# Scratch row for the second mean square in the fused pair of RMS norms between the two blocks

A Trainium2 kernel in raw Bass, reviewed for correctness before it was run.

## The reference

~~~python
import jax, jax.numpy as jnp
from jax import lax
import numpy as np
import math
D_MODEL = 1024
BATCH = 1
SEQ = 256
DEPTH = 2
CHUNK = 64
EPS = 1e-6
HEAD_DIM = 64
ATTN_WIDTH = D_MODEL // 2
ATTN_HEADS = ATTN_WIDTH // HEAD_DIM
ROPE_DIM = HEAD_DIM // 4
ROPE_THETA = 500000.0
IDX_HEADS = 4
IDX_DIM = 64
IDX_SCALE = (IDX_DIM ** -0.5) * (IDX_HEADS ** -0.5)
TOPK_MAX = 256
QBLOCK = 64
CONV_WIDTH = D_MODEL // 2
CONV_GROUPS = 8
CONV_K = 3
N_BRANCH = 2
MLP_HIDDEN = 4 * D_MODEL
PROJ_SIZES = (ATTN_WIDTH, ATTN_WIDTH, ATTN_WIDTH, IDX_HEADS * IDX_DIM, IDX_DIM, IDX_HEADS,
              CONV_WIDTH, CONV_WIDTH, CONV_WIDTH, N_BRANCH * D_MODEL)
IN_COLS = sum(PROJ_SIZES)
def rmsnorm(x, g):
    xf = x.astype(jnp.float32)
    y = xf * lax.rsqrt(jnp.mean(xf * xf, axis=-1, keepdims=True) + EPS)
    return (y * g.astype(jnp.float32)).astype(x.dtype)
def rope_tables(T):
    inv = 1.0 / (ROPE_THETA ** (jnp.arange(0, ROPE_DIM, 2, dtype=jnp.float32) / ROPE_DIM))
    ang = jnp.arange(T, dtype=jnp.float32)[:, None] * inv[None, :]
    return jnp.cos(ang), jnp.sin(ang)
def apply_partial_rope(x, cos, sin):
    half = ROPE_DIM // 2
    xr = x[..., :ROPE_DIM].astype(jnp.float32)
    x1, x2 = xr[..., :half], xr[..., half:]
    c = cos[None, :, None, :]
    s = sin[None, :, None, :]
    rot = jnp.concatenate([x1 * c - x2 * s, x2 * c + x1 * s], axis=-1)
    return jnp.concatenate([rot.astype(x.dtype), x[..., ROPE_DIM:]], axis=-1)
def dsa_attention(q, k, v, iq, ik, iw):
    B, T, H, Dh = q.shape
    topk = min(TOPK_MAX, T // 4)
    nblk = T // QBLOCK
    key_pos = jnp.arange(T)
    scale = Dh ** -0.5
    ikf = ik.astype(jnp.float32)
    def block(i):
        t0 = i * QBLOCK
        qb = lax.dynamic_slice_in_dim(q, t0, QBLOCK, axis=1)
        iqb = lax.dynamic_slice_in_dim(iq, t0, QBLOCK, axis=1).astype(jnp.float32)
        iwb = lax.dynamic_slice_in_dim(iw, t0, QBLOCK, axis=1).astype(jnp.float32)
        tpos = t0 + jnp.arange(QBLOCK)
        limit = (tpos // CHUNK + 1) * CHUNK
        admissible = key_pos[None, :] < limit[:, None]
        logits = jnp.einsum('bthd,bsd->bths', iqb, ikf)
        score = jnp.einsum('bths,bth->bts', jax.nn.relu(logits), iwb) * IDX_SCALE
        score = jnp.where(admissible[None], score, -jnp.inf)
        _, idx = lax.top_k(score, topk)
        valid = idx < limit[None, :, None]
        kg = jax.vmap(lambda kk, ii: kk[ii])(k, idx)
        vg = jax.vmap(lambda vv, ii: vv[ii])(v, idx)
        s = jnp.einsum('bthd,btkhd->bthk', qb, kg).astype(jnp.float32) * scale
        s = jnp.where(valid[:, :, None, :], s, -jnp.inf)
        p = jax.nn.softmax(s, axis=-1).astype(v.dtype)
        return jnp.einsum('bthk,btkhd->bthd', p, vg)
    out = lax.map(block, jnp.arange(nblk))
    return out.transpose(1, 0, 2, 3, 4).reshape(B, T, H * Dh)
def short_conv(xc, conv_w):
    T = xc.shape[1]
    xp = jnp.pad(xc, ((0, 0), (CONV_K - 1, 0), (0, 0)))
    out = xp[:, 0:T] * conv_w[0]
    for j in range(1, CONV_K):
        out = out + xp[:, j:j + T] * conv_w[j]
    return out
def first_inputs(seed: int = 0) -> dict:
    key = jax.random.key(seed)
    ks = jax.random.split(key, 12)
    f32 = jnp.float32
    x = jax.random.normal(ks[0], (BATCH, SEQ, D_MODEL), f32)
    norm_mix = 1.0 + 0.02 * jax.random.normal(ks[1], (DEPTH, D_MODEL), f32)
    w_in = jax.random.normal(ks[2], (DEPTH, D_MODEL, IN_COLS), f32) * D_MODEL ** -0.5
    conv_w = jax.random.normal(ks[3], (DEPTH, CONV_K, CONV_WIDTH), f32) * CONV_K ** -0.5
    w_attn_out = jax.random.normal(ks[4], (DEPTH, ATTN_WIDTH, D_MODEL), f32) * ATTN_WIDTH ** -0.5
    w_conv_out = jax.random.normal(ks[5], (DEPTH, CONV_WIDTH, D_MODEL), f32) * CONV_WIDTH ** -0.5
    w_mix_out = jax.random.normal(ks[6], (DEPTH, D_MODEL, D_MODEL), f32) * D_MODEL ** -0.5
    norm_mlp = 1.0 + 0.02 * jax.random.normal(ks[7], (DEPTH, D_MODEL), f32)
    w_mlp_up = jax.random.normal(ks[8], (DEPTH, D_MODEL, MLP_HIDDEN), f32) * D_MODEL ** -0.5
    w_mlp_down = jax.random.normal(ks[9], (DEPTH, MLP_HIDDEN, D_MODEL), f32) * MLP_HIDDEN ** -0.5
    norm_final = 1.0 + 0.02 * jax.random.normal(ks[10], (D_MODEL,), f32)
    return {"x": x, "norm_mix": norm_mix, "w_in": w_in, "conv_w": conv_w,
            "w_attn_out": w_attn_out, "w_conv_out": w_conv_out, "w_mix_out": w_mix_out,
            "norm_mlp": norm_mlp, "w_mlp_up": w_mlp_up, "w_mlp_down": w_mlp_down,
            "norm_final": norm_final}
def first_block(x, norm_mix, w_in, conv_w, w_attn_out, w_conv_out, w_mix_out,
              norm_mlp, w_mlp_up, w_mlp_down, norm_final):
    B, T, D = x.shape
    cos, sin = rope_tables(T)
    offsets = np.cumsum(PROJ_SIZES)[:-1].tolist()
    for l in range(DEPTH):
        u = rmsnorm(x, norm_mix[l])
        proj = u @ w_in[l]
        q, k, v, iq, ik, iw, cB, cC, ch, g = jnp.split(proj, offsets, axis=-1)
        q = apply_partial_rope(q.reshape(B, T, ATTN_HEADS, HEAD_DIM), cos, sin)
        k = apply_partial_rope(k.reshape(B, T, ATTN_HEADS, HEAD_DIM), cos, sin)
        v = v.reshape(B, T, ATTN_HEADS, HEAD_DIM)
        iq = apply_partial_rope(iq.reshape(B, T, IDX_HEADS, IDX_DIM), cos, sin)
        ik = apply_partial_rope(ik[:, :, None, :], cos, sin)[:, :, 0, :]
        y_attn = dsa_attention(q, k, v, iq, ik, iw) @ w_attn_out[l]
        y_conv = (cB * short_conv(cC * ch, conv_w[l])) @ w_conv_out[l]
        gates = jax.nn.sigmoid(g.reshape(B, T, N_BRANCH, D))
        merged = gates[:, :, 0] * y_attn + gates[:, :, 1] * y_conv
        x = x + merged @ w_mix_out[l]
        u = rmsnorm(x, norm_mlp[l])
        x = x + jnp.square(jax.nn.relu(u @ w_mlp_up[l])) @ w_mlp_down[l]
    return rmsnorm(x, norm_final)
DEPTH_2 = 1
N_HEADS_A = 8
N_KV_A = 2
GROUP_A = N_HEADS_A // N_KV_A
N_HEADS_B = 8
WINDOW = 128
WIN_BLOCK = 128
T5_BUCKETS = 32
T5_MAX_DIST = 128
GRID_W = 64
NA_ROWS = 8
NA_COLS = 16
PEER_HEADS = 8
PEER_KEYS = 128
N_EXPERTS = PEER_KEYS * PEER_KEYS
PEER_QDIM = 256
PEER_HALF = PEER_QDIM // 2
PEER_TOPK = 16
PEER_CHUNK = 128
NEG = -1e30
W_QA = N_HEADS_A * HEAD_DIM
W_KVA = N_KV_A * HEAD_DIM
W_B = N_HEADS_B * HEAD_DIM
D_MIX = W_QA + W_B
D_IN = W_QA + 2 * W_KVA + 3 * W_B
IN_SPLITS = [W_QA, W_QA + W_KVA, W_QA + 2 * W_KVA, W_QA + 2 * W_KVA + W_B, W_QA + 2 * W_KVA + 2 * W_B]
def rms_norm(x, g):
    xf = x.astype(jnp.float32)
    y = xf * lax.rsqrt(jnp.mean(xf * xf, axis=-1, keepdims=True) + EPS)
    return (y * g.astype(jnp.float32)).astype(x.dtype)
def modulate(h, shift, scale):
    return h * (1.0 + scale[:, None, :]) + shift[:, None, :]
def t5_bucket(rel):
    half = T5_BUCKETS // 2
    max_exact = half // 2
    ret = jnp.where(rel > 0, half, 0)
    n = jnp.abs(rel)
    nf = jnp.maximum(n, 1).astype(jnp.float32)
    large = max_exact + (jnp.log(nf / max_exact) / math.log(T5_MAX_DIST / max_exact)
                         * (half - max_exact)).astype(jnp.int32)
    large = jnp.minimum(large, half - 1)
    return ret + jnp.where(n < max_exact, n, large)
def windowed_gqa(q, k, v, sink, t5_table):
    B, S = q.shape[0], q.shape[1]
    nb = S // WIN_BLOCK
    span = WIN_BLOCK + 2 * WINDOW
    pad = ((0, 0), (WINDOW, WINDOW), (0, 0), (0, 0))
    k_pad = jnp.pad(k, pad)
    v_pad = jnp.pad(v, pad)
    i = jnp.arange(WIN_BLOCK)[:, None]
    j = jnp.arange(span)[None, :]
    rel = j - WINDOW - i
    band = jnp.abs(rel) <= WINDOW
    bias = t5_table[t5_bucket(rel)].transpose(2, 0, 1).astype(jnp.float32)
    scale = HEAD_DIM ** -0.5
    sink_f = sink.astype(jnp.float32)
    def block(b):
        qb = lax.dynamic_slice_in_dim(q, b * WIN_BLOCK, WIN_BLOCK, axis=1)
        qb = qb.reshape(B, WIN_BLOCK, N_KV_A, GROUP_A, HEAD_DIM)
        kb = lax.dynamic_slice_in_dim(k_pad, b * WIN_BLOCK, span, axis=1)
        vb = lax.dynamic_slice_in_dim(v_pad, b * WIN_BLOCK, span, axis=1)
        s = jnp.einsum('bqgrd,bkgd->bgrqk', qb, kb).astype(jnp.float32)
        s = s.reshape(B, N_HEADS_A, WIN_BLOCK, span) * scale + bias
        kpos = b * WIN_BLOCK - WINDOW + jnp.arange(span)
        valid = band & ((kpos >= 0) & (kpos < S))[None, :]
        s = jnp.where(valid, s, NEG)
        sink_col = jnp.broadcast_to(sink_f[None, :, None, None], (B, N_HEADS_A, WIN_BLOCK, 1))
        p = jax.nn.softmax(jnp.concatenate([s, sink_col], axis=-1), axis=-1)[..., :span]
        p = p.astype(v.dtype).reshape(B, N_KV_A, GROUP_A, WIN_BLOCK, span)
        o = jnp.einsum('bgrqk,bkgd->bqgrd', p, vb)
        return o.reshape(B, WIN_BLOCK, N_HEADS_A * HEAD_DIM)
    out = lax.map(block, jnp.arange(nb))
    return out.transpose(1, 0, 2, 3).reshape(B, S, N_HEADS_A * HEAD_DIM)
def neighbourhood_attention(q, k, v, rpb):
    B, S = q.shape[0], q.shape[1]
    rows = S // GRID_W
    kr = min(NA_ROWS, rows)
    q_g = q.reshape(B, rows, GRID_W, N_HEADS_B, HEAD_DIM)
    k_g = k.reshape(B, rows, GRID_W, N_HEADS_B, HEAD_DIM)
    v_g = v.reshape(B, rows, GRID_W, N_HEADS_B, HEAD_DIM)
    cols = jnp.arange(GRID_W)
    col_start = jnp.clip(cols - NA_COLS // 2, 0, GRID_W - NA_COLS)
    col_idx = col_start[:, None] + jnp.arange(NA_COLS)[None, :]
    col_off = col_idx - cols[:, None] + (NA_COLS - 1)
    scale = HEAD_DIM ** -0.5
    rpb_f = rpb.astype(jnp.float32)
    def row_block(r):
        rs = jnp.clip(r - kr // 2, 0, rows - kr)
        q_r = lax.dynamic_index_in_dim(q_g, r, axis=1, keepdims=False)
        k_band = lax.dynamic_slice_in_dim(k_g, rs, kr, axis=1)
        v_band = lax.dynamic_slice_in_dim(v_g, rs, kr, axis=1)
        k_win = k_band[:, :, col_idx]
        v_win = v_band[:, :, col_idx]
        s = jnp.einsum('bchd,bkcwhd->bhckw', q_r, k_win).astype(jnp.float32) * scale
        row_off = rs + jnp.arange(kr) - r + (NA_ROWS - 1)
        bias = rpb_f[:, row_off[None, :, None], col_off[:, None, :]]
        s = (s + bias[None]).reshape(B, N_HEADS_B, GRID_W, kr * NA_COLS)
        p = jax.nn.softmax(s, axis=-1).reshape(B, N_HEADS_B, GRID_W, kr, NA_COLS).astype(v.dtype)
        return jnp.einsum('bhckw,bkcwhd->bchd', p, v_win)
    out = lax.map(row_block, jnp.arange(rows))
    return out.transpose(1, 0, 2, 3, 4).reshape(B, S, N_HEADS_B * HEAD_DIM)
def peer(h, w_query, sub_keys, u_experts, v_experts):
    B, S, D = h.shape
    tokens = h.reshape(B * S // PEER_CHUNK, PEER_CHUNK, D)
    def chunk(xc):
        qh = (xc @ w_query).reshape(PEER_CHUNK, PEER_HEADS, PEER_QDIM)
        s1 = jnp.einsum('thd,hnd->thn', qh[..., :PEER_HALF], sub_keys[:, 0]).astype(jnp.float32)
        s2 = jnp.einsum('thd,hnd->thn', qh[..., PEER_HALF:], sub_keys[:, 1]).astype(jnp.float32)
        v1, i1 = lax.top_k(s1, PEER_TOPK)
        v2, i2 = lax.top_k(s2, PEER_TOPK)
        cand = (v1[..., :, None] + v2[..., None, :]).reshape(PEER_CHUNK, PEER_HEADS, PEER_TOPK * PEER_TOPK)
        vs, ci = lax.top_k(cand, PEER_TOPK)
        e1 = jnp.take_along_axis(i1, ci // PEER_TOPK, axis=-1)
        e2 = jnp.take_along_axis(i2, ci % PEER_TOPK, axis=-1)
        idx = e1 * PEER_KEYS + e2
        g = jax.nn.softmax(vs, axis=-1)
        u_sel = u_experts[idx]
        v_sel = v_experts[idx]
        z = jnp.einsum('td,thkd->thk', xc, u_sel)
        a = (jax.nn.gelu(z.astype(jnp.float32)) * g).astype(xc.dtype)
        return jnp.einsum('thk,thkd->td', a, v_sel)
    out = lax.map(chunk, tokens)
    return out.reshape(B, S, D)
def second_inputs(seed: int = 0) -> dict:
    key = jax.random.key(seed)
    ks = jax.random.split(key, 20)
    f32 = jnp.float32
    D = D_MODEL
    nrm = lambda k, shape, s: jax.random.normal(k, shape, f32) * s
    return {
        "x": nrm(ks[0], (BATCH, SEQ, D), 1.0),
        "c": nrm(ks[1], (BATCH, D), 1.0),
        "w_ada": nrm(ks[2], (DEPTH_2, D, 6 * D), 0.5 * D ** -0.5),
        "b_ada": nrm(ks[3], (DEPTH_2, 6 * D), 0.02),
        "norm1_g": 1.0 + nrm(ks[4], (DEPTH_2, D), 0.02),
        "w_in": nrm(ks[5], (DEPTH_2, D, D_IN), D ** -0.5),
        "sink_a": nrm(ks[6], (DEPTH_2, N_HEADS_A), 0.5),
        "t5_table": nrm(ks[7], (T5_BUCKETS, N_HEADS_A), 0.3),
        "rpb_b": nrm(ks[8], (DEPTH_2, N_HEADS_B, 2 * NA_ROWS - 1, 2 * NA_COLS - 1), 0.3),
        "out_norm_a": 1.0 + nrm(ks[9], (DEPTH_2, W_QA), 0.02),
        "out_norm_b": 1.0 + nrm(ks[10], (DEPTH_2, W_B), 0.02),
        "w_out": nrm(ks[11], (DEPTH_2, D_MIX, D), D_MIX ** -0.5),
        "norm2_g": 1.0 + nrm(ks[12], (DEPTH_2, D), 0.02),
        "w_query": nrm(ks[13], (DEPTH_2, D, PEER_HEADS * PEER_QDIM), D ** -0.5),
        "sub_keys": nrm(ks[14], (DEPTH_2, PEER_HEADS, 2, PEER_KEYS, PEER_HALF), PEER_HALF ** -0.5),
        "u_experts": nrm(ks[15], (DEPTH_2, N_EXPERTS, D), D ** -0.5),
        "v_experts": nrm(ks[16], (DEPTH_2, N_EXPERTS, D), 1.0),
        "final_g": 1.0 + nrm(ks[17], (D,), 0.02),
    }
def second_block(x, c, w_ada, b_ada, norm1_g, w_in, sink_a, t5_table, rpb_b, out_norm_a, out_norm_b,
              w_out, norm2_g, w_query, sub_keys, u_experts, v_experts, final_g):
    B, S, D = x.shape
    c_act = jax.nn.silu(c)
    for layer in range(DEPTH_2):
        ada = c_act @ w_ada[layer] + b_ada[layer]
        shift1, scale1, gate1, shift2, scale2, gate2 = jnp.split(ada, 6, axis=-1)
        h = modulate(rms_norm(x, norm1_g[layer]), shift1, scale1)
        proj = h @ w_in[layer]
        qa, ka, va, qb, kb, vb = jnp.split(proj, IN_SPLITS, axis=-1)
        o_a = windowed_gqa(qa.reshape(B, S, N_HEADS_A, HEAD_DIM),
                           ka.reshape(B, S, N_KV_A, HEAD_DIM),
                           va.reshape(B, S, N_KV_A, HEAD_DIM),
                           sink_a[layer], t5_table)
        o_b = neighbourhood_attention(qb.reshape(B, S, N_HEADS_B, HEAD_DIM),
                                      kb.reshape(B, S, N_HEADS_B, HEAD_DIM),
                                      vb.reshape(B, S, N_HEADS_B, HEAD_DIM),
                                      rpb_b[layer])
        mixed = jnp.concatenate([rms_norm(o_a, out_norm_a[layer]),
                                 rms_norm(o_b, out_norm_b[layer])], axis=-1)
        x = x + gate1[:, None, :] * (mixed @ w_out[layer])
        h2 = modulate(rms_norm(x, norm2_g[layer]), shift2, scale2)
        x = x + gate2[:, None, :] * peer(h2, w_query[layer], sub_keys[layer],
                                          u_experts[layer], v_experts[layer])
    return rms_norm(x, final_g)
def setup_inputs(seed=0):
    out = dict(first_inputs(seed))
    for name, value in second_inputs(seed + 1).items():
        if name != "x":
            out[name + "_2"] = value
    return out
def reference(
    x, norm_mix, w_in, conv_w, w_attn_out, w_conv_out, w_mix_out, norm_mlp, w_mlp_up,
    w_mlp_down, norm_final, c_2, w_ada_2, b_ada_2, norm1_g_2, w_in_2, sink_a_2, t5_table_2,
    rpb_b_2, out_norm_a_2, out_norm_b_2, w_out_2, norm2_g_2, w_query_2, sub_keys_2, u_experts_2,
    v_experts_2, final_g_2,
):
    x = first_block(
        x, norm_mix, w_in, conv_w, w_attn_out, w_conv_out, w_mix_out, norm_mlp, w_mlp_up,
        w_mlp_down, norm_final,
    )
    return second_block(
        x, c_2, w_ada_2, b_ada_2, norm1_g_2, w_in_2, sink_a_2, t5_table_2, rpb_b_2,
        out_norm_a_2, out_norm_b_2, w_out_2, norm2_g_2, w_query_2, sub_keys_2, u_experts_2,
        v_experts_2, final_g_2,
    )
_drawn_inputs = setup_inputs
def setup_inputs(seed=0):
    import zlib
    import numpy as np
    out = dict(_drawn_inputs(seed))
    spreads = {}
    factors = {'norm1_g_2': 4.387,
     'sink_a_2': 64.0,
     'out_norm_a_2': 58.667,
     'out_norm_b_2': 51.328,
     'final_g_2': 23.235,
     'norm2_g_2': 13.419}
    for name, (base, spread) in spreads.items():
        noise = np.random.default_rng([zlib.crc32(name.encode()), seed]).standard_normal(out[name].shape)
        drawn = base * np.exp(spread * noise) if base else spread * noise
        out[name] = __import__('jax').numpy.asarray(drawn.astype(out[name].dtype))
    for name, factor in factors.items():
        out[name] = (out[name] * factor).astype(out[name].dtype)
    return out
~~~

## The kernel before

This version failed with a data race:

~~~text
RaceCondition: Single-core race (core 0)
WRITE(st) without proper synchronization with prior op READ(st) which is DVE instruction #860, but this WRITE is only synchronized with DVE instructions through #859.
Prior Instruction I-7701 : DVE TensorScalarPtr wait:S[s_ve]>=359 out=[dt.float32@st2_set+2:[[12, 128], [1, 2]]] in=[dt.float32@st_set:[[20, 128], [1, 2]], 0.0009765625, 0.000001] op0=AluOpType.mult reverse0=False op1=AluOpType.add reverse1=False apply_transpose=False is_tensor_scalar_addr=False is_scalar_tensor_tensor=False is_tensor_tensor_scan=False negate_second_output=False  update:S[s_ve]++1
Current Instruction I-7703 : DVE TensorScalarPtr wait:S[s_ve]>=360 out=[dt.float32@st_set:[[20, 128], [1, 2]]] in=[dt.float32@st_set+18:[[20, 128], [1, 2]], 0.0009765625] op0=AluOpType.mult reverse0=False op1=AluOpType.bypass reverse1=False apply_transpose=False is_tensor_scalar_addr=False is_scalar_tensor_tensor=False is_tensor_tensor_scan=False negate_second_output=False  update:S[s_ve]++1
~~~

Parts that the change does not touch are left out, as marked.

~~~python
import numpy as np
from contextlib import ExitStack
import concourse.bass as bass
from concourse import mybir
F32 = mybir.dt.float32
F32R = mybir.dt.float32r
U32 = mybir.dt.uint32
ALU = mybir.AluOpType
ACT = mybir.ActivationFunctionType
AX = mybir.AxisListType
ENG = mybir.EngineType
P = 128
T, D = 256, 1024
NT, KD = T // P, D // P
LAYERS = 2
H, DH = 8, 64
W = H * DH
KW = W // P
IH = 4
TOPK = T // 4
CHUNK = 64
TAPS = 3
HID = 4 * D
KH = HID // P
ROPE, ROPE_THETA = DH // 4, 500000.0
EPS = 1e-6
WINDOW, T5_BUCKETS, T5_MAX = 128, 32, 128
GRID_W, NA_ROWS, NA_COLS = 64, 8, 16
ROWS = T // GRID_W
PH, PK, PT = 8, 128, 16
BIAS_W = T + P
T5_W = BIAS_W + P
NA_DR = 2 * ROWS - 1
ROOT_GUESS = float(0x5F3759DF)
BIG = 1e30
OUT_OF_BLOCK = -3.0e38
TAKEN = -3.4e38
PIECE = 1024
RING = 4
AHEAD = 3
N_LAYER = 60 + 2 * KH
ADA_GROUPS = 6
ADA_RING = 4
ADA_PER_LAYER = ADA_GROUPS // LAYERS
N_MIXER2 = 18 + KD
N_QUERY = 2 * PH
N_PIECES = LAYERS * N_LAYER + N_MIXER2 + N_QUERY + 2 * PK
SEL_PIECES = 8
FIRST = PH * SEL_PIECES + RING
# ... lines 50 to 72 left out
def build(nc, stream, x_in, gains1, gains2, gain_cols, conv_w, w_ada, b_ada, c_cols, kept_in, rope_in, na_mask_in,
          t5_in, t5_hot, rpb_pad, sinks, sub_keys, gain_out, out):
    ctx = ExitStack()
    with ctx:
        def sb(c, name, shape, dt=F32):
            return c.enter_context(nc.sbuf_tensor(name, shape, dt))
        def sem(name):
            return ctx.enter_context(nc.semaphore(name))
        t5_dram = nc.dram_tensor("t5_by_distance", [1, H * T5_W], F32, kind="Internal").ap()
        t5_rows = nc.dram_tensor("t5_rows", [P, H * T5_W], F32, kind="Internal").ap()
        rpb_rows = nc.dram_tensor("rpb_rows", [GRID_W, H * NA_DR * P], F32, kind="Internal").ap()
        x_dram = nc.dram_tensor("x_parked", [NT, P, D], F32, kind="Internal").ap()
        ada_dram = nc.dram_tensor("ada_rows", [ADA_GROUPS, D], F32, kind="Internal").ap()
# ... lines 86 to 93 left out
        ident, iota, iota16 = kept[:, 0:P], kept[:, P:2 * P], kept[:, 2 * P:2 * P + PT]
        st = sb(ctx, "st", [P, 10, NT])
        c_col, c_tmp = sb(ctx, "c_col", [P, KD]), sb(ctx, "c_tmp", [P, 2, KD])
        one, one_r = sb(ctx, "one", [P, 1]), sb(ctx, "one_r", [P, 1], F32R)
        c_col = c_col[:, :]
        bank = [ctx.enter_context(nc.psum_tensor(f"bank{i}", [P, 512], F32)) for i in range(8)]
# ... lines 100 to 132 left out
        PE = Line(nc.tensor, sem("s_pe"))
        AC = Line(nc.scalar, sem("s_ac"))
        VE = Line(nc.vector, sem("s_ve"))
        lines = (PE, AC, VE)
        compute = bass.OrderedEngineSet([ENG.PE, ENG.Activation, ENG.DVE])
        V, S, M, G = nc.vector, nc.scalar, nc.tensor, nc.gpsimd
# ... lines 139 to 207 left out
        def inverse_root(ss, width, n):
            v = ss[:, 1, 0:n]
            m = VE.go(ss_marks, V.tensor_scalar, v, ss[:, 0, 0:n], 1.0 / width, EPS, ALU.mult, ALU.add)
            return root(ss, n, m)
        def root(ss, n, m):
# ... lines 213 to 222 left out
        def row_scales(x, junk, marks):
            for tt in range(NT):
                for n in range(2):
                    cols = slice(n * 512, (n + 1) * 512)
                    m = AC.go((marks[tt][n],), S.activation, junk[:, tt, cols], x[:, tt, cols],
                              ACT.Square, accum_out=st[:, 5 + n, tt:tt + 1])
                yield
            m = VE.go((m,), V.tensor_tensor, st[:, 0, :], st[:, 5, :], st[:, 6, :], ALU.add)
            ss_marks[:] = [m]
            scales[:] = [inverse_root(st, D, NT)]
            yield
        def norm_to_u(x, xn, gain, marks, shift=None):
            yield from row_scales(x, xn, marks)
            yield from scaled_to_u(x, xn, gain, shift)
        def scaled_to_u(x, xn, gain, shift=None):
            r = scales[0]
            for tt in range(NT):
                for g in range(KD // 4):
                    cols = slice(g * 512, (g + 1) * 512)
                    m = VE.go((r,), V.scalar_tensor_tensor, xn[:, tt, cols], x[:, tt, cols],
                              st[:, 3, tt:tt + 1], gain[:, cols], ALU.mult, ALU.mult)
                    if shift is not None:
                        m = VE.go((m,), V.tensor_tensor, xn[:, tt, cols], xn[:, tt, cols],
# ... lines 246 to 280 left out
        SAME_GROUP = [slice(h, h + 2) for h in range(0, H, 2)]
        SAME_PARITY = [slice(h, h + 3, 2) for h in (0, 1, 4, 5)]
# ... lines 283 to 479 left out
        for layer in range(LAYERS):
# ... lines 481 to 483 left out
            U = (u_hi, u_lo)
# ... lines 485 to 711 left out
                    nc.tensor.wait_ge(s_act, (tile - 2) * 3 + 1)
                m = piece_b([bank[4 + q][:, 0:T]], *U)
                nc.scalar.wait_ge(*m)
                if not first:
                    nc.scalar.wait_ge(s_act, (tile - 2) * 3 + 3)
                nc.scalar.activation(relu[:, q, :], bank[4 + q][:, 0:T], ACT.Relu).then_inc(s_relu, 1)
                nc.vector.wait_ge(s_relu, tile + 1)
                nc.vector.tensor_tensor(relu[:, q, :], relu[:, q, :], bank[4 + q][:, 0:T],
                                        ALU.mult).then_inc(s_act, 1)
                nc.vector.wait_ge(s_act, tile * 3 + 1)
                if not first:
                    nc.vector.wait_ge(s_used, m[1] + 1)
                nc.vector.tensor_copy(a_hi[:, q, :], relu[:, q, :]).then_inc(s_act, 1)
                nc.vector.wait_ge(s_act, tile * 3 + 2)
                nc.vector.tensor_tensor(a_lo[:, q, :], relu[:, q, :], a_hi[:, q, :].bitcast(F32),
                                        ALU.subtract).then_inc(s_act, 1)
            def down(q, tile, first, last):
                nc.tensor.wait_ge(s_act, tile * 3 + 3)
                s = next_piece()
                for tt in range(NT):
                    for n in range(2):
                        i = mm3(acc[tt][n], a_hi[:, q, tt * P:(tt + 1) * P],
                                a_lo[:, q, tt * P:(tt + 1) * P], w_hi[:, s, n * 512:(n + 1) * 512],
                                w_lo[:, s, n * 512:(n + 1) * 512], first, last)
                        if last:
                            bank_marks[tt][n] = PE.done(i) if tt + n < NT else None
                m = used(i)
                if last:
                    bank_marks[NT - 1][1] = m
                return m
            def ada_piece(g, k):
                n = layer * (ADA_PER_LAYER * KD) + g * KD + k
                nc.vector.wait_ge(s_wada[k % ADA_RING],
                                  layer * (16 * ADA_PER_LAYER * KD // ADA_RING)
                                  + g * (16 * KD // ADA_RING) + 16 * (k // ADA_RING + 1))
                if k == 0:
                    nc.vector.wait_ge(s_bada, layer * (16 * ADA_PER_LAYER) + 16 * ADA_PER_LAYER)
                else:
                    nc.vector.wait_ge(s_ada, n)
                total = ada_acc[:, bass.ds(g, 1), :].rearrange("p a n -> p (a n)")
                nc.vector.scalar_tensor_tensor(total, ada_raw[:, k % ADA_RING, :], c_act[:, k:k + 1], total,
                                               ALU.mult, ALU.add).then_inc(s_ada, 1)
            def ada_split(g):
                n = layer * ADA_PER_LAYER + g
                total = ada_acc[:, bass.ds(g, 1), :].rearrange("p a n -> p (a n)")
                nc.scalar.wait_ge(s_ada, n * KD + KD)
                nc.scalar.activation(ada_hi, total, ACT.Copy).then_inc(s_ahi, 1)
                nc.vector.wait_ge(s_ahi, n + 1)
                nc.vector.tensor_tensor(ada_lo, total, ada_hi.bitcast(F32), ALU.subtract).then_inc(s_alo, 1)
            def ada_sum(g):
                n = layer * ADA_PER_LAYER + g
                ones = one_r[:, 0:1].to_broadcast([P, P])
                nc.tensor.wait_ge(s_alo, n + 1)
                for half in range(2):
                    cols = slice(half * 512, (half + 1) * 512)
                    M.matmul(bank[6 + half][:, :], ones, ada_hi[:, cols], start=True, stop=False,
                             skip_group_check=True)
                    i = M.matmul(bank[6 + half][:, :], ones, ada_lo[:, cols], start=False, stop=True,
                                 skip_group_check=True)
                i.then_inc(s_asum, 1)
                nc.scalar.wait_ge(s_asum, n + 1)
                nc.scalar.wait_ge(s_free, n + 1)
                for half in range(2):
                    i = nc.scalar.activation(ada_row[:, half * 512:(half + 1) * 512], bank[6 + half][0:1, :],
                                             ACT.Copy)
                i.then_inc(s_row, 1)
            tile0 = layer * KH
            up(0, tile0 + 0, True)
            up(1, tile0 + 1, True)
            for q in range(2):
                up(q, tile0 + 2 + q)
                down(q, tile0 + q, q == 0, False)
            base = at["piece"]
            quads = at["quads"]
            with nc.Fori(0, ADA_PER_LAYER, engines=compute) as g:
                at["quads"], at["piece"] = quads + g * (2 * KD // RING), base
                for k in range(KD):
                    up(k % 2, tile0 + g * KD + (4 + k))
                    if k < KD - 1:
                        ada_piece(g, k)
                    down(k % 2, tile0 + g * KD + (2 + k), False, False)
                    if k == KD - 2:
                        ada_piece(g, KD - 1)
                        ada_split(g)
                ada_sum(g)
            at["quads"], at["piece"] = quads, base + ADA_PER_LAYER * KD * 2
            for n in range(ADA_PER_LAYER * KD, KH - 4):
                up(n % 2, tile0 + 4 + n)
                down(n % 2, tile0 + 2 + n, False, False)
            for q in range(2):
                m = down(q, tile0 + KH - 2 + q, False, q == 1)
            for b in (4, 5):
                free[b] = ((s_act, (layer + 1) * KH * 3),)
            for b in (6, 7):
                free[b] = ((s_row, (layer + 1) * ADA_PER_LAYER),)
            m = add_to_x(x)
            if layer < LAYERS - 1:
                run(row_scales(x, xn, m))
            nc.scalar.wait_ge(s_free, (layer + 1) * ADA_PER_LAYER + 1)
            assert at["piece"] == (layer + 1) * N_LAYER
        ph1a.close()
        ph1b = ph1.enter_context(ExitStack())
        gains_b = sb(ph1b, "gains_b", [P, 2, D])
        gate1 = sb(ph1b, "gate1", [P, D])
        gcol = sb(ph1b, "gcol", [P, 2, KD])
        acol = sb(ph1b, "acol", [P, 4, KD])
        st2, sst = sb(ph1b, "st2", [P, 6, NT]), sb(ph1b, "sst", [P, 2, 6, NT])
        mx_hi, mx_lo = sb(ph1b, "mx_hi", [P, KD, T], F32R), sb(ph1b, "mx_lo", [P, KD, T], F32R)
        p2 = sb(ph1b, "p2", [P, H, T])
        ob_sb = sb(ph1b, "ob_sb", [P, NT, W])
        bias_a, bias_b = sb(ph1b, "bias_a", [P, H, BIAS_W]), sb(ph1b, "bias_b", [P, H, BIAS_W])
        na_mask = sb(ph1b, "na_mask", [P, GRID_W])
        sink = sb(ph1b, "sink", [P, H])
        rows2 = sb(ph1b, "rows2", [P, 5, H])
        kaT, vaT = sb(ph1b, "kaT", [P, T]), sb(ph1b, "vaT", [P, T])
        va = sb(ph1b, "va", [P, NT, P])
        qbT = sb(ph1b, "qbT", [P, KW, T])
        hT = sb(ph1b, "hT", [P, 4, T])
        og, junk = sb(ph1b, "og", [P, 2, W]), sb(ph1b, "junk", [P, 2, W])
        G.wait_ge(s_naw, 16 * 8)
        G.wait_ge(s_t5r, 16 * 8)
        start_ada(LAYERS - 1)
        G.dma_start(gains_b[:, :, :], gains2.partition_broadcast(P)).then_inc(s_gain2, 16)
        G.dma_start(gcol[:, :, :], gain_cols).then_inc(s_gain2, 16)
        row = H * NA_DR * P
        def load_bias_b(half, h):
            G.dma_start(
                bias_b[half * GRID_W:(half + 1) * GRID_W, h, :].rearrange("p (q c) -> p q c", c=GRID_W),
                bass.AP(tensor=rpb_rows.tensor, offset=(h * NA_DR + 1 - half) * P + GRID_W - 1,
                        ap=[[row - 1, GRID_W], [P, BIAS_W // GRID_W], [1, GRID_W]])).then_inc(s_na, 16)
        def load_column(j, g, done):
            G.dma_start(acol[:, j, :], ada_dram[g:g + 1, :].rearrange("a (k p) -> p (a k)", p=P),
                        allow_slow_non_contiguous=True).then_inc(done, 16)
        for j in range(2):
            load_column(j, j, s_ada1)
        for n in range(ADA_PER_LAYER * KD):
            load_ada(LAYERS - 1, n)
            if n == 6:
                G.dma_start(bias_a[:, :, :], bass.AP(tensor=t5_rows.tensor, offset=P - 1,
                                                     ap=[[H * T5_W - 1, P], [T5_W, H], [1, BIAS_W]])
                            ).then_inc(s_t5b, 16)
                G.dma_start(na_mask[:, :], na_mask_in).then_inc(s_na, 16)
                G.dma_start(sink[:, :], sinks.partition_broadcast(P)).then_inc(s_sink, 16)
            if n >= 8:
                load_bias_b((n - 8) // H, (n - 8) % H)
            if n % KD == 3 and n > KD:
                store_ada((LAYERS - 1) * ADA_PER_LAYER + n // KD - 1)
        store_ada(ADA_GROUPS - 1)
        G.dma_start(gate1[:, :], ada_dram[2:3, :].partition_broadcast(P).rearrange(
            "p a n -> p (a n)")).then_inc(s_ada2, 16)
        for j, g in ((2, 3), (3, 4)):
            load_column(j, g, s_ada2)
        ada_norm1, ada_rest = (s_ada1, 16 * 2), (s_ada2, 16 * 3)
        got = {}
        space_lo = space[:, 0:2, :]
        space_hi = space[:, 2:4, :]
        def column_scale(j, side):
            return VE.go((side, (s_gain2, 32)), V.scalar_tensor_tensor, acol[:, 2 * j + 1, :],
                         acol[:, 2 * j + 1, :], 1.0, gcol[:, j, :], ALU.add, ALU.mult)
        def modulated_to_u(src, marks, scaled, j):
            ready, late = [], []
            VE.wait(scaled)
            def lower_tile(k, m, m1):
                ready.append((m1, VE.go((m, m1), V.tensor_tensor, u_lo[:, k, :], hT[:, k % 4, :],
                                        u_hi[:, k, :].bitcast(F32), ALU.subtract)))
            for g in range(KD // 2):
                b = (6, 7, 0, 1)[g]
                i = transposes(b, [src[:, tt, k * P:(k + 1) * P] for k in (2 * g, 2 * g + 1) for tt in range(NT)],
                               marks)
                for e in range(2):
                    k = 2 * g + e
                    m = VE.go((i, *(ready[k - 4] if k >= 4 else ())), V.tensor_scalar, hT[:, k % 4, :],
                              bank[b][:, e * T:(e + 1) * T], acol[:, 2 * j + 1, k:k + 1],
                              acol[:, 2 * j, k:k + 1], ALU.mult, ALU.add)
                    m1 = AC.go((m,), S.activation, u_hi[:, k, :], hT[:, k % 4, :], ACT.Copy)
                    late.append((k, m, m1))
                    if len(late) > 1:
                        lower_tile(*late.pop(0))
                free[b] = (m,)
            lower_tile(*late.pop(0))
            return ready
        def squares(src, junk, row, marks, tt):
            for n in range(2):
                cols = slice(n * 512, (n + 1) * 512)
                m = AC.go((marks[tt][n],), S.activation, junk[:, tt, cols], src[:, tt, cols], ACT.Square,
                          accum_out=st[:, row + n, tt:tt + 1])
            return m
        x_marks = m
        scaled = column_scale(0, ada_norm1)
        g_marks = [[None, None], [None, None]]
        for tt in range(NT):
            for n in range(2):
                cols = slice(n * 512, (n + 1) * 512)
                g_marks[tt][n] = VE.go((x_marks[tt][n], (s_gain2, 32)), V.tensor_tensor, xn[:, tt, cols],
                                       x[:, tt, cols], gains_b[:, 0, cols], ALU.mult)
            m = squares(x, space_lo, 5, x_marks, tt)
            m = squares(xn, space_hi, 7, g_marks, tt)
        m1 = VE.go((m,), V.tensor_tensor, st[:, 0, :], st[:, 5, :], st[:, 6, :], ALU.add)
        m = VE.go((m,), V.tensor_tensor, st[:, 9, :], st[:, 7, :], st[:, 8, :], ALU.add)
        m1 = VE.go((m1,), V.tensor_scalar, st2[:, 1, :], st[:, 0, :], 1.0 / D, EPS, ALU.mult, ALU.add)
        m = VE.go((m,), V.tensor_scalar, st[:, 0, :], st[:, 9, :], 1.0 / D, None, ALU.mult)
        m = VE.go((m, m1), V.scalar_tensor_tensor, st[:, 1, :], st2[:, 1, :], EPS, st[:, 0, :],
                  ALU.mult, ALU.add)
        both = root(st, NT, m)
        for tt in range(NT):
            m = VE.go((both, *g_marks[tt]), V.tensor_scalar, xn[:, tt, :], xn[:, tt, :],
                      st[:, 3, tt:tt + 1], None, ALU.mult)
        h_ready = modulated_to_u(xn, (m,), scaled, 0)
        U = (u_hi, u_lo)
        r1_mark = root(st2, NT, m1)
        for tt in range(NT):
            r1_mark = VE.go((r1_mark, *g_marks[tt]), V.scalar_tensor_tensor, x[:, tt, :], x[:, tt, :],
                            st2[:, 3, tt:tt + 1], gains_b[:, 0, :], ALU.mult, ALU.mult)
        bb = bias_b[:, :, :].rearrange("p h (q c) -> p (h q) c", c=GRID_W)
        got["bias_b"] = VE.go(
            ((s_na, 16 * (1 + 2 * H)),), V.tensor_tensor, bb, bb,
            na_mask[:, :].unsqueeze(1).to_broadcast([P, H * BIAS_W // GRID_W, GRID_W]), ALU.add)
        bufs = [{**buf, "score_banks": (0, 1), "turn_banks": (6, 0)},
                {"p": p2, "pt": xn[:, :, :].rearrange("p t (h n) -> p t h n", h=H), "rows": rows2,
                 "score_banks": (2, 3), "turn_banks": (7, 2)}]
        def unit(tt, kind, q, k, v, bias, bias_mark, o, ready, order, turn_banks, limit=None):
            own = bufs[tt]
            p, pt = own["p"], own["pt"]
            mx, nm, sm, ri, es = (own["rows"][:, j, :] for j in range(5))
            for hp, heads in enumerate(order):
                sbank = own["score_banks"][hp % 2]
                take(sbank)
                PE.wait(*(got[name] for name in ready[hp]))
                for e, h in enumerate(range(H)[heads]):
                    i = M.matmul(bank[sbank][:, e * T:(e + 1) * T], q(h), k(h), start=True, stop=True,
                                 skip_group_check=True)
                m = PE.done(i)
                m = VE.go((m, *bias_mark, own.get("p_free")), V.scalar_tensor_tensor, p[:, heads, :],
                          bank[sbank][:, :].rearrange("p (a n) -> p a n", a=2), DH ** -0.5, bias(heads),
                          ALU.mult, ALU.add)
                free[sbank] = (m,)
                if hp == 1:
                    yield
            if limit is None:
                m = VE.go((m,), V.tensor_reduce, nm, p[:, :, :], AX.X, ALU.max, negate=True)
            else:
                m = VE.go((m,), V.tensor_reduce, mx, p[:, :, :], AX.X, ALU.max)
                m = VE.go((m,), V.tensor_tensor, mx, mx, limit, ALU.max)
                m = VE.go((m,), V.tensor_scalar, nm, mx, -1.0, None, ALU.mult)
                e_m = VE.go((m,), V.tensor_tensor, es, limit, nm, ALU.add)
            yield
            for h in range(H):
                m1 = AC.go((m,), S.activation, p[:, h, :], p[:, h, :], ACT.Exp, bias=nm[:, h:h + 1],
                           accum_out=sm[:, h:h + 1])
                if h == H // 2 - 1:
                    yield
            if limit is not None:
                e_m = AC.go((e_m,), S.activation, es, es, ACT.Exp)
                m = VE.go((m1, e_m), V.tensor_tensor, sm, sm, es, ALU.add)
                r_m = VE.go((m,), V.reciprocal, ri, sm)
            else:
                r_m = VE.go((m1,), V.reciprocal, ri, sm)
            yield
            marks = []
            for kt in range(NT):
                for g in range(2):
                    b = turn_banks[g]
                    i = transposes(b, [p[:, h, kt * P:(kt + 1) * P] for h in range(4 * g, 4 * g + 4)], (m1,))
                    dst = pt[:, kt, 4 * g:4 * g + 4, :]
                    src = bank[b][:, :].rearrange("p (h n) -> p h n", h=4)
                    if g:
                        m = VE.go((i, own.get("pt_free")), V.tensor_copy, dst, src)
                    else:
                        m = AC.go((i, own.get("pt_free")), S.activation, dst, src, ACT.Copy)
                    free[b] = (m,)
                    marks.append(m)
                own["p_free"] = i
                yield
            b = turn_banks[0]
            take(b)
            PE.wait(*marks, got[("vat", "vb")[kind]])
            for h in range(H):
                for kt in range(NT):
                    i = M.matmul(bank[b][:, h * DH:(h + 1) * DH], pt[:, kt, h, :], v(kt, h),
                                 start=kt == 0, stop=kt == NT - 1, skip_group_check=True)
            i = PE.done(i)
            own["pt_free"] = i
            m = VE.go((i, r_m, own.get("o_read")), V.tensor_tensor, o.rearrange("p (h d) -> p h d", h=H),
                      bank[b][:, :].rearrange("p (h d) -> p h d", h=H),
                      ri.unsqueeze(2).to_broadcast([P, H, DH]), ALU.mult)
            free[b] = (m,)
            cols = slice(kind * W, (kind + 1) * W)
            og_m = VE.go((m, own.get("og_free")), V.tensor_tensor, og[:, tt, :], o, gains_b[:, 1, cols], ALU.mult)
            yield
            b = turn_banks[1]
            i = transposes(b, [og[:, tt, c * P:(c + 1) * P] for c in range(KW)], (og_m,))
            own["og_free"] = i
            rows = slice(tt * P, (tt + 1) * P)
            m2, m1 = split_bank(bank[b][:, :].rearrange("p (k n) -> p k n", k=KW),
                                mx_hi[:, kind * KW:(kind + 1) * KW, rows],
                                mx_lo[:, kind * KW:(kind + 1) * KW, rows], i)
            free[b] = (m1, m2)
            got["mixed", kind, tt] = (m1, m2)
            got["squares", kind, tt] = AC.go((m,), S.activation, junk[:, tt, :], o, ACT.Square,
                                             accum_out=sst[:, kind, 0, tt:tt + 1])
            yield
        def unit_a(tt):
            return unit(
                tt, 0, lambda h: qT[(h // 4) * DH:(h // 4 + 1) * DH, h % 4, tt * P:(tt + 1) * P],
                lambda h: kaT[(h // 4) * DH:(h // 4 + 1) * DH, :],
                lambda kt, h: va[:, kt, (h // 4) * DH:(h // 4 + 1) * DH],
                lambda heads: bias_a[:, heads, P * (1 - tt):P * (1 - tt) + T], ((s_t5b, 16), (s_sink, 16)),
                o_sb[:, tt, :], [("ka", ("qa", 0)), (("qa", 0),), (("qa", 2),), (("qa", 2),)],
                [slice(h, h + 2) for h in (0, 4, 2, 6)], (6, 0) if tt == 0 else (7, 2), sink[:, :])
        def unit_b(tt):
            return unit(
                tt, 1, lambda h: qbT[(h % 2) * DH:(h % 2 + 1) * DH, h // 2, tt * P:(tt + 1) * P],
                lambda h: kT[(h % 2) * DH:(h % 2 + 1) * DH, h // 2, :],
                lambda kt, h: v_sb[:, kt, h * DH:(h + 1) * DH],
                lambda heads: bias_b[:, heads, P * (1 - tt):P * (1 - tt) + T], (got["bias_b"],),
                ob_sb[:, tt, :], [(("qb", 1),), (("qb", 1),), (("qb", 3),), (("qb", 3),)],
                SAME_PARITY, (6, 4) if tt == 0 else (7, 5))
        def turned_va():
            take(7)
            PE.wait(got["va"])
            for tt in range(NT):
                i = M.transpose(bank[7][:, tt * P:(tt + 1) * P], vaT[:, tt * P:(tt + 1) * P], ident)
            i = PE.done(i)
            got["vat"] = VE.go((i,), V.tensor_copy, va[:, :, :].rearrange("p a n -> p (a n)"),
                               bank[7][:, 0:NT * P])
            free[7] = (got["vat"],)
        def evicted(b, dst, n, m):
            m = AC.go((m,), S.activation, dst, bank[b][:, 0:n], ACT.Copy)
            free[b] = (m,)
            return m
        def project():
            take(4)
            m = piece_b([bank[4][:, 0:T]], *U, ready=h_ready)
            got["ka"] = evicted(4, kaT[:, :], T, m)
            yield
            for f in (0, 2):
                b = 5 if f == 0 else 4
                take(b)
                piece_b([bank[b][:, 0:T]], *U)
                yield
                m = piece_b([bank[b][:, T:2 * T]], *U)
                got["qa", f] = evicted(b, qT[:, f:f + 2, :].rearrange("p a n -> p (a n)"), 2 * T, m)
                yield
            take(5)
            m = piece_b([bank[5][:, 0:T]], *U)
            got["va"] = evicted(5, vaT[:, :], T, m)
            yield
            for f in range(KW):
                b = 4 + f % 2
                take(b)
                m = piece_b([bank[b][:, 0:T]], *U)
                AC.go((m,), S.activation, kT[:, f, :], bank[b][:, 0:T], ACT.Copy)
                yield
                m = piece_b([bank[b][:, T:2 * T]], *U)
                m = AC.go((m,), S.activation, qbT[:, f, :], bank[b][:, T:2 * T], ACT.Copy)
                free[b] = (m,)
                got["qb", f] = m
                yield
            take(4), take(5)
            for g in range(KD // 2):
                m = piece_a([[bank[4][:, :]], [bank[5][:, :]]], U, (2 * g, 2 * g + 1), 512,
                            g == 0, g == KD // 2 - 1)
                if g < KD // 2 - 1:
                    yield
            for tt in range(NT):
                mv = AC.go((m,), S.activation, v_sb[:, tt, :], bank[4 + tt][:, :], ACT.Copy)
                free[4 + tt] = (mv,)
            got["vb"] = mv
            yield
        def branch_scales(kind):
            marks = [got["squares", kind, tt] for tt in range(NT)]
            m = VE.go(marks, V.tensor_scalar, sst[:, kind, 1, :], sst[:, kind, 0, :], 1.0 / W, EPS,
                      ALU.mult, ALU.add)
            return root(sst[:, kind, :, :], NT, m)
        def out_pieces(kind):
            acc = acc_banks()
            for tt in range(NT):
                PE.wait(*got["mixed", kind, tt])
            for k in range(kind * KW, (kind + 1) * KW):
                piece_a(acc, (mx_hi, mx_lo), (k,), D, k % KW == 0, k % KW == KW - 1)
                yield
        def add_branch(kind, r, tt):
            for n in range(2):
                cols = slice(n * 512, (n + 1) * 512)
                b = 2 * tt + n
                m = VE.go((bank_marks[tt][n], r, ada_rest, got.get(("hT", n))), V.scalar_tensor_tensor,
                          added[:, n, :], bank[b][:, :], sst[:, kind, 3, tt:tt + 1], gate1[:, cols],
                          ALU.mult, ALU.mult)
                free[b] = (m,)
                m = VE.go((m, r1_mark), V.tensor_tensor, x[:, tt, cols], x[:, tt, cols], added[:, n, :], ALU.add)
                got["hT", n] = m
                x_marks[tt][n] = m
        added = hT[:, :, :].rearrange("p (n a) m -> p n (a m)", n=2)
        main, a0, a1, b0, b1 = project(), unit_a(0), unit_a(1), unit_b(0), unit_b(1)
        beside = {3: (a0,), 4: (a1,), 5: (a0,), 6: (a1,), 7: (a0, a1), 8: (a0, a1), 9: (a0,),
                  10: (a1, a0), 11: (a1, a0), 12: (a1, b0), 13: (a0, a1), 14: (a1, b0), 15: (b1, b0),
                  16: (b1,), 17: (b0, b1)}
        for n, _ in enumerate(main):
            if n == 5:
                turned_va()
            for u in beside.get(n, ()):
                next(u, None)
# ... lines 1114 to 1132 left out
        for tt in range(NT):
            m = squares(x, space_lo, 5, x_marks, tt)
        m = VE.go((m,), V.tensor_tensor, st[:, 0, :], st[:, 5, :], st[:, 6, :], ALU.add)
        ss_marks[:] = [m]
        m = inverse_root(st, D, NT)
        for tt in range(NT):
            m = VE.go((m,), V.tensor_scalar, xn[:, tt, :], x[:, tt, :], st[:, 3, tt:tt + 1], None, ALU.mult)
        h2_ready = modulated_to_u(xn, (m,), scaled, 1)
        AC.wait(x_marks[NT - 1][1])
        S.dma_start(x_dram.rearrange("t p d -> p t d"), x[:, :, :]).then_inc(s_park, 16)
        ph1.close()
        Z = sb(ctx, "Z", [P, PK * T])
        sel = sb(ctx, "sel", [P, 3, T])
        GROUP = 4
# ... lines 1147 to 1192 left out
        CH = Line(nc.vector, s_chain)
# ... lines 1194 to 1440 left out
        for tt in range(NT):
            for n in range(2):
                cols = slice(n * 512, (n + 1) * 512)
                m1 = VE.go((m,), V.scalar_tensor_tensor, yo[:, tt, cols], xr[:, tt, cols],
                           st[:, 3, tt:tt + 1], gf[:, cols], ALU.mult, ALU.mult)
                nc.sync.wait_ge(*m1)
                nc.sync.dma_start(out[tt * P:(tt + 1) * P, cols], yo[:, tt, cols]).then_inc(s_out, 16)
# ... lines 1448 to 1487 left out
def kept_table():
    row = np.arange(P, dtype=np.float32)
    return np.concatenate([np.eye(P, dtype=np.float32), np.tile(row, (P, 1)),
                           np.tile(row[:PT], (P, 1))], 1)
# ... lines 1492 to 1518 left out
def na_column_mask():
# ... lines 1520 to 1522 left out
    return np.tile(np.where(seen, 0.0, -BIG).astype(np.float32), (2, 1))
def kernel(**inputs):
# ... lines 1525 to 1556 left out
    args = {k: nc.dram_tensor(k, v.shape, F32, kind="ExternalInput").ap() for k, v in arrays.items()}
    out = nc.dram_tensor("out", (T, D), F32, kind="ExternalOutput").ap()
# ... lines 1559 to 1562 left out
~~~

## The change

The code fuses the final norm of the first block with the first norm of the second. It takes sums of squares of `x` and of `x * gain` side by side, then forms one combined inverse root, so that the modulated input of the second block does not wait for the first norm's own root. The mean square of the scaled rows now goes to row 4 of `st`, and row 0 keeps the plain sum that the neighbouring instruction reads. The two short Vector chains can then run close together without sharing a row.

~~~diff
--- before.py
+++ after.py
@@ -908,10 +908,10 @@
             m = squares(xn, space_hi, 7, g_marks, tt)
         m1 = VE.go((m,), V.tensor_tensor, st[:, 0, :], st[:, 5, :], st[:, 6, :], ALU.add)
         m = VE.go((m,), V.tensor_tensor, st[:, 9, :], st[:, 7, :], st[:, 8, :], ALU.add)
         m1 = VE.go((m1,), V.tensor_scalar, st2[:, 1, :], st[:, 0, :], 1.0 / D, EPS, ALU.mult, ALU.add)
-        m = VE.go((m,), V.tensor_scalar, st[:, 0, :], st[:, 9, :], 1.0 / D, None, ALU.mult)
-        m = VE.go((m, m1), V.scalar_tensor_tensor, st[:, 1, :], st2[:, 1, :], EPS, st[:, 0, :],
+        m = VE.go((m,), V.tensor_scalar, st[:, 4, :], st[:, 9, :], 1.0 / D, None, ALU.mult)
+        m = VE.go((m, m1), V.scalar_tensor_tensor, st[:, 1, :], st2[:, 1, :], EPS, st[:, 4, :],
                   ALU.mult, ALU.add)
         both = root(st, NT, m)
         for tt in range(NT):
             m = VE.go((both, *g_marks[tt]), V.tensor_scalar, xn[:, tt, :], xn[:, tt, :],
~~~

## The check

The check is the build for the chip, then a run in the instruction-level simulator with its race detector on. The run must end, and the outputs must be finite and agree with the reference within bounds. The ways it can end:

A. it passes
B. a data race: two accesses to the same memory (SBUF, PSUM or DRAM) that nothing orders, a PSUM bank conflict among them
C. a semaphore race: a wait that different increments can meet, or an increment or clear that is not ordered with a wait and can change what the wait sees
D. deadlock or hang: instructions wait on each other for ever, whether the build finds the cycle, the simulator stops, or the run times out
E. NaN or inf turns up in an output or on the way
F. wrong values: finite, but they differ from the reference by more than the check allows
G. a read of memory that was never written or still holds another tile's data, or an access out of bounds
H. the build refuses the kernel: no space, an operand or instruction that the hardware rules do not allow, or a check of the builder such as low-precision accumulation
I. the chip stops the program with an error

## The review, before the run

The earlier report names a write of `st[:, 0, :]` that waits for `s_ve >= 360` while the previous Vector instruction still reads that row. Numbering from the report:
- the `st[:, 0]` sum is 359;
- the `st[:, 9]` sum is 360;
- the `st2[:, 1]` instruction is 361;
- the `st[:, 4]` instruction is now 362;
- the `scalar_tensor_tensor` into `st[:, 1]` is 363.

**Row 4 of `st`, the new write.** Instruction 362 waits for 360, so it may overlap 361. 361 reads row 0 and writes `st2` row 1; 362 reads row 9 and writes row 4. At a stride of 20 elements with runs of two, row 4 is elements 8 and 9 and row 0 is elements 0 and 1, so they are disjoint. If an earlier `root` used row 4 as scratch, that was in a layer norm, long before 360 and covered by the wait.

**Readers of row 4.** 363 waits on `(m, m1)`, that is 362 and 361, so both inputs are complete. This matters because the Trainium skill's VectorE page says that program order on that engine does not make a same-engine read after write safe. `both = root(st, NT, m)` starts from 363, so any reuse of rows 0, 2, 4 or 5 inside `root` comes after 363 has read row 4.

**Does `root` need row 0?** Its body is not shown. `inverse_root` reads row 0 itself, puts the value in row 1 and then calls `root`. `branch_scales` does the same with `sst`, and `st2` has no visible write of row 0 before its `root`. Row 1 is therefore the input, and leaving the sum in row 0 changes nothing.

**`st2`.** `r1_mark = root(st2, NT, m1)` waits for 361. 363 also reads `st2[:, 1]`, but `root` keeps its input row, and the Vector queue has passed later waits in `modulated_to_u` by then.

**Rows 5 to 8.** ScalarE writes them through `accum_out`. The `st[:, 0]` sum waits for the last `squares` mark, and ScalarE marks are in order, so all eight activations are covered.

**`xn`.** It is scaled in place after `both`, which descends from the last `squares(xn, ...)`, so the ScalarE reads are finished. Its reuse as `pt` for the second unit comes behind PE marks later than the transposes of `xn`.

**`x`.** The late `scalar_tensor_tensor` into `x` waits for `r1_mark` and `g_marks[tt]`. VE has already waited for the ScalarE reads. `add_branch` takes `r1_mark` before it adds.

**`hT` ring of four.** Tile `k` waits for `ready[k - 4]`. `lower_tile` lags by one, so at `k = 4` entries 0 to 2 exist. The last tile is popped after the loop.

**Semaphore counts.** `s_na` gets one mask and 16 bias loads, and the wait is `16 * (1 + 2 * H)`, which is 17 DMAs. `s_ada1` gets two, `s_ada2` three (the gate and two columns), and `s_gain2` two. The edit moves no increment, adds no instruction and adds no wait that could close a cycle.

**Shapes and build.** `st` is `[P, 10, NT]`, so row 4 exists. The slice has the same shape, dtype and start partition as row 0, and no new space is needed.

**Numerics.** With `a = mean(x^2) + EPS` and `s = mean((x*g)^2)`, the double norm is `x*g / sqrt(s + EPS*a)`. 363 computes `st2[:, 1] * EPS + st[:, 4]`, exactly that argument. It is positive, so the root is finite. The multiplication order differs from the reference only by rounding, with a small risk of flipping a near tie in the expert top-k.

**Least trust.** The run has never gone past this point in the shown version, so the attention units and the omitted lines behind it are unproven by the report. In the shown code the reuse of `p`, `pt`, `rows` and `og` is covered by `p_free`, `pt_free`, `og_free` and the PE marks. With `a0` advanced at steps 3, 5, 7, 8, 9, 10 and 11, its normalisation is issued before `b0` starts at 12.

Chances: A 0.86, B 0.06, C 0.01, D 0.01, E 0.01, F 0.03, G 0.01, H 0.005, I 0.005.

Forecast: A

## The result

The version failed with a data race.

~~~text
PsumBankConflict: PSUM bank conflict (core 0): Activation READ(bank4) and the earlier PE WRITE(bank4) both use PSUM bank 4, partitions 0-31, and nothing orders them: the earlier instruction is PE instruction #5374 and engine Activation is only synchronized with PE instructions through #5359. Two engines may not access one 2048-byte PSUM bank within the same 32-partition quadrant at the same time, reads included and whether or not their bytes overlap (here partitions 0-127 on PE and 0-127 on Activation): the bank is one single-ported RAM per partition and the hardware does not arbitrate. On trn2 the NEFF runs to completion and NRT reports TRAINIUM_NC_ERROR_TYPE_PSUM_COLLISION (NRT_EXEC_COMPLETED_WITH_ERR, code 1004), a colliding read can return corrupted data and a colliding Activation or DVE write is mostly dropped; measured for every pairing of a PE write, an Activation read or write and a DVE read or write in one block, clean across quadrants and across banks. Order the two with a semaphore wait, or put them on different banks. (neuron-cc's scheduler fences such pairs, in a pass concourse does not run; Tile serializes the accesses to each PSUM bank.)
Prior Instruction I-8142 :  PE Matmult out=[dt.float32@bank4_set+256:[[512, 128], [1, 256]]] in=[dt.float32r@u_lo_set+768:[[2048, 128], [1, 256]], dt.float32r@w_hi_set+3456:[[4096, 128], [1, 128]]] start_tensor_calc=False stop_tensor_calc=False tile_size=(128, 128) tile_position=(0, 0) 
Current Instruction I-8107 : ACT Activation wait:S[s_used]>=255 out=[dt.float32@kT_set:[[1024, 128], [1, 256]]] in=[dt.float32@bank4_set:[[512, 128], [1, 256]], 0, 1, 0] func=ActivationFunctionType.Copy  update:S[s_ac]++1
~~~

## The repair

A later version passed the same check. Against the failing version:

~~~diff
--- before.py
+++ after.py
@@ -1053,22 +1053,22 @@
                 got["qa", f] = evicted(b, qT[:, f:f + 2, :].rearrange("p a n -> p (a n)"), 2 * T, m)
                 yield
             take(5)
             m = piece_b([bank[5][:, 0:T]], *U)
             got["va"] = evicted(5, vaT[:, :], T, m)
             yield
             for f in range(KW):
                 b = 4 + f % 2
                 take(b)
-                m = piece_b([bank[b][:, 0:T]], *U)
+                piece_b([bank[b][:, 0:T]], *U)
+                yield
+                m = piece_b([bank[b][:, T:2 * T]], *U)
                 AC.go((m,), S.activation, kT[:, f, :], bank[b][:, 0:T], ACT.Copy)
-                yield
-                m = piece_b([bank[b][:, T:2 * T]], *U)
                 m = AC.go((m,), S.activation, qbT[:, f, :], bank[b][:, T:2 * T], ACT.Copy)
                 free[b] = (m,)
                 got["qb", f] = m
                 yield
             take(4), take(5)
             for g in range(KD // 2):
                 m = piece_a([[bank[4][:, :]], [bank[5][:, :]]], U, (2 * g, 2 * g + 1), 512,
                             g == 0, g == KD // 2 - 1)
                 if g < KD // 2 - 1:
~~~

## Why

**The fault.** The lines are in `project()`, which the change does not touch:

`m = piece_b([bank[b][:, 0:T]], *U)`
`AC.go((m,), S.activation, kT[:, f, :], bank[b][:, 0:T], ACT.Copy)`
`yield`
`m = piece_b([bank[b][:, T:2 * T]], *U)`

The first piece fills columns 0 to 255 of a bank. ScalarE is told to copy them as soon as that piece is done. TensorE then goes on to columns 256 to 511 of the same bank, and nothing makes it wait for the copy. `take(b)` stands only before the first half, and `free[b] = (m,)` is set only after the copy of the second half. The halves do not share a byte, but a bank is one RAM per partition.

**Tying the message to the trip.** `kT_set` without an offset is `kT[:, 0, :]`, so `f` is 0 and `b` is 4.

The wait agrees if `s_used` counts one per piece. `N_LAYER` is 60 + 2 * 32 = 124, so two layers use 248 pieces. `ka` is piece 249, the `qa` halves are 250 to 253, `va` is 254, and the first half at `f = 0` is 255. The copy waits for exactly `S[s_used]>=255`.

The other party writes `bank4_set+256`, the second half, which is piece 256. Its weights are at `w_hi_set+3456`, which is 3 * 1024 + 384. That is ring slot 3, and 255 mod 4 is 3 counting pieces from zero.

Between the two halves the yield of step 6 advances `a1`. It issues four score matmuls and waits for score banks and for `("qa", 2)`, whose copy comes before the `kT` copy on ScalarE. None of these orders the `kT` copy. Four score matmuls and eleven of the second half make up the gap from #5359 to #5374 if each `k` takes three matmuls. The body of the matmul helper is left out, so that last count is only a fit.

Events in order: piece 255 ends and ScalarE may read; TensorE passes the score matmuls and writes the upper half; ScalarE's read is synchronised only through #5359.

**The edit under review.** Moving the scaled mean square to `st[:, 4, :]` has nothing to do with this conflict. The first piece of `project()` uses `ready=h_ready`, which descends from `both`, so the edited chain ran and the earlier report on `st` did not return. The `kT` lines are the same in the version before, where the run stopped earlier.

**The repair.** It issues both halves first and places the `kT` copy after the second `piece_b`, behind that piece's mark. Matmuls complete in program order, so this mark covers both halves and TensorE is done with the bank when ScalarE reads it. The next use of the bank waits through `free[b]` for the later `qbT` copy, and ScalarE is in order. This is a cure, not a silencing: the missing order now exists. Dropping `m =` from the first call is only tidying. The `qa` loop already had this form.

Delaying the copy costs no shown reader its data: `unit_b` takes `kT` under the `("qb", f)` marks, which always came after both copies. The version with this repair passed.

**Not settled.** The later trips have the same form, but no run shows them colliding. Whether the outputs would have been wrong is also not shown.

## On a chip

Yes, it can do harm: the Trainium skill's PSUM page says the hardware does not arbitrate between a TensorE write and a ScalarE read of one bank and quadrant, even at disjoint columns. If the two overlap, the run ends with status 1004, and the read, here of bank 4 into `kT`, can return wrong data. Whether the two overlap in time on a given run of this kernel is not shown.

## The review in hindsight

The review closed the edited rows correctly, and the run bears that out: the report on `st` is gone. The step that went wrong is "In the shown code the reuse of `p`, `pt`, `rows` and `og` is covered by `p_free`, `pt_free`, `og_free` and the PE marks." That list holds SBUF buffers and no PSUM bank. The review had just noted that "The run has never gone past this point in the shown version", yet banks 4 and 5 in `project()` were never traced.

It was assumed that the code behind the old stop was sound wherever a mark could be found. The `kT` copy does have a mark, but that mark orders only the read after the first write. The opposite direction, the next TensorE write of the same bank against that read, has no line.

Two loops in the same function show it side by side. The `qa` loop runs both halves and then evicts once with `2 * T` columns. The `KW` loop evicts `bank[b][:, 0:T]`, yields, and writes `bank[b][:, T:2 * T]` with no `take` and no `free[b]` between. Asking of each bank who writes it next after each read would have found it, and 0.06 for B was too low for that much code never yet run.

## What to carry to other kernels

When a fix clears a fault that stopped a run early, everything after that stop is still unproven, so trace it as if it were new code. For every PSUM bank, list the accesses in code order and find the wait between each neighbouring pair on different engines, in both directions. Column halves of one bank on the same partitions are not separate buffers: an eviction of one half needs an order against a matmul into the other half. Making the first eviction wait for the last write of the bank, and the next write wait for every eviction, is one way to get it.
